# Transformer layers: pooling mixer, two attentions, MLPs and mixture of experts

A Trainium2 kernel in raw Bass, and a series of changes to it. Each change is traced through the code, then its result is given.

The kernel keeps the 256-token residual stream in SBUF and streams weights through a ring of four slots. The sync engine reloads a slot after a wait on `chunks_used`, and PE raises `chunks_used` with the last matmul that reads a chunk; `slot_loaded` tells PE that a chunk has landed. PE writes all products into the eight PSUM banks of `ps`, ScalarE applies `Exp`, `Ln`, `Relu` and scaled copies, and VectorE does normalisation, routing and gating. The expert stage runs 8 batches of 4 experts with 32 slots each, and repeats them in further passes while `n_most` exceeds the slots already served. Counting semaphores order all engines, and each engine follows its own instruction stream.

## The inputs

The reference program's inputs, by name, type and shape:

~~~text
x: float32 [1, 256, 1024]
pool_w: float32 [1, 4, 256, 256]
pool_scale: float32 [1, 1024]
w_q: float32 [1, 1024, 1024]
w_kv: float32 [1024, 2048]
kv_norm_g: float32 [1024]
w_o: float32 [1, 1024, 1024]
w_up: float32 [2, 1024, 4096]
w_down: float32 [2, 4096, 1024]
mix_pre_g: float32 [2, 1024]
mix_post_g: float32 [2, 1024]
mlp_pre_g: float32 [2, 1024]
mlp_post_g: float32 [2, 1024]
attn_norm_g_2: float32 [1, 1024]
w_in_2: float32 [1, 1024, 3072]
conv_w_2: float32 [1, 3, 512]
conv_out_g_2: float32 [1, 512]
q_norm_g_2: float32 [1, 64]
k_norm_g_2: float32 [1, 64]
lambda_q1_2: float32 [1, 64]
lambda_k1_2: float32 [1, 64]
lambda_q2_2: float32 [1, 64]
lambda_k2_2: float32 [1, 64]
attn_subln_g_2: float32 [1, 128]
w_out_2: float32 [1, 1024, 1024]
ffn_norm_g_2: float32 [1, 1024]
w_router_group_2: float32 [1, 1024, 4]
w_router_expert_2: float32 [1, 1024, 32]
w_exp_gate_2: float32 [1, 4, 8, 1024, 512]
w_exp_up_2: float32 [1, 4, 8, 1024, 512]
w_exp_down_2: float32 [1, 4, 8, 512, 1024]
~~~

## The kernel

This version passes the check below. Parts that the changes do not touch are left out, as marked.

~~~python
from contextlib import ExitStack
import concourse.bass as bass
import numpy as np
from concourse import mybir
P = 128
D = 1024
T = 256
TT = T // P
KD = D // P
FF = 4096
COLS = 512
EPS = 1e-6
NEG = -1e30
HEADS, DH = 16, 64
WINDOWS = (2, 4, 8, 16)
HEADS2, VD = 4, 128
LAM_INIT = 0.2
NG, NE = 4, 8
FE = 512
SLOTS = 32
BATCH = P // SLOTS
GROUPS = NG * NE // BATCH
PASSES = T // SLOTS
RING = 4
CHUNK = 4096
CPB = 12
ALU = mybir.AluOpType
ACT = mybir.ActivationFunctionType
F32 = mybir.dt.float32
I32 = mybir.dt.int32
AX = mybir.AxisListType
C_IDENT, C_NTRI, C_NONE, C_STRICT, C_CAUSAL, C_BEFORE, C_ONES, C_BLOCK, C_IOTA, C_RANK, C_END = (
# ... lines 33 to 54 left out
N_POOL = 0
N_MLP = (1, 25)
N_KV = 17
N_WO = 23
N_IN = 41
IN_BANKS = (4, 6, 2, 4, 6)
N_WOUT = 47
N_MOE = 49
PAIRS = RING // 2
PAIR_ITERS = FF // COLS // PAIRS
N_NORMS_PRE = 6
def build(nc, a, out):
    ctx = ExitStack()
    with ctx:
        def sb(name, shape, dt=F32):
            return ctx.enter_context(nc.sbuf_tensor(name, shape, dt))
        def sem(name):
            return ctx.enter_context(nc.semaphore(name))
# ... lines 73 to 106 left out
        ps = ctx.enter_context(nc.psum_tensor("ps", [P, 8, COLS], F32))
        acc = ps[:, 0:4, :].rearrange("p (t b) c -> p t (b c)", t=TT)
        def wk(b):
            return ps[:, 4 + b, :]
# ... lines 111 to 148 left out
        G = kbuf[:, 0:256].rearrange("p (s c) -> p s c", s=TT)
        Gw = kbuf[:, 256:512].rearrange("p (s c) -> p s c", s=TT)
        S = kbuf[:, 512:768]
# ... lines 152 to 248 left out
        N_LATE = 6 + 3 + 4 + 3 + 2 + 4 + 2
        EARLY = 16 * 2
        EARLY_ROWS = 16 * 3
        LATE = 16 * N_LATE
        block = ctx.enter_context(nc.Block())
        class Order:
            def __init__(self, eng, s):
                self.eng, self.s, self.base, self.n = eng, s, 0, 0
            def __call__(self, ins):
                self.n += 1
                ins.then_inc(self.s, 1)
                self.eng.wait_ge(self.s, self.base + self.n)
        def slot(n):
            return ring[:, n % RING, :]
        def kd_rows(w):
            return w.rearrange("(p k) n -> p k n", k=KD)
        def std_rows(w):
            return w.rearrange("(m p) n -> p m n", p=P)
        def chunk_source(n):
            if n == N_POOL:
                return a["pool_w"][0].rearrange("g (c p) d -> p (g c) d", p=P), 8, 256
            if N_KV <= n < N_KV + 6:
                w, c = [("w_kv", 0), ("w_kv", 1), ("w_q", 0), ("w_q", 1), ("w_kv", 2), ("w_kv", 3)][n - N_KV]
                src = a[w] if w == "w_kv" else a[w][0]
                return kd_rows(src)[:, :, c * COLS:(c + 1) * COLS], KD, COLS
            if N_WO <= n < N_WO + 2:
                return std_rows(a["w_o"][0])[:, 4 * (n - N_WO):4 * (n - N_WO) + 4, :], 4, D
            if N_IN <= n < N_IN + 6:
                c = [3, 4, 0, 2, 1, 5][n - N_IN]
                return kd_rows(a["w_in_2"][0])[:, :, c * COLS:(c + 1) * COLS], KD, COLS
            return std_rows(a["w_out_2"][0])[:, 4 * (n - N_WOUT):4 * (n - N_WOUT) + 4, :], 4, D
        @block.sync
        def _(sp):
            sp.dma_start(x[:, :, :], a["x"][0].rearrange("(s p) d -> p s d", p=P)).then_inc(x_loaded, 16)
            sp.dma_start(consts[:, :], a["consts"]).then_inc(early_loaded, 16)
            sp.dma_start(kbuf[:, :], a["poolm"]).then_inc(early_loaded, 16)
            def load(n, src, m, w):
                if n >= RING:
                    sp.wait_ge(chunks_used, n - RING + 1)
                sp.dma_start(slot(n)[:, 0:m * w].rearrange("p (m w) -> p m w", m=m), src)\
                  .then_inc(slot_loaded[n % RING], 16)
            def mlp(layer):
                up, down = kd_rows(a["w_up"][layer]), std_rows(a["w_down"][layer])
                n0 = N_MLP[layer]
                with sp.Fori(0, PAIR_ITERS) as i:
                    for j in range(PAIRS):
                        n = n0 + 2 * j
                        if n >= RING:
                            sp.wait_ge(chunks_used, i * RING + (n - RING + 1))
                        else:
                            sp.wait_ge(chunks_used, i * RING)
                        sp.dma_start(slot(n).rearrange("p (m w) -> p m w", m=KD),
                                     up[:, :, bass.ds(i * (PAIRS * COLS) + j * COLS, COLS)])\
                          .then_inc(slot_loaded[n % RING], 16)
                        if n + 1 >= RING:
                            sp.wait_ge(chunks_used, i * RING + (n + 1 - RING + 1))
                        else:
                            sp.wait_ge(chunks_used, i * RING)
                        sp.dma_start(slot(n + 1).rearrange("p (m w) -> p m w", m=4),
                                     down[:, bass.ds(i * (PAIRS * 4) + j * 4, 4), :])\
                          .then_inc(slot_loaded[(n + 1) % RING], 16)
            load(N_POOL, *chunk_source(N_POOL))
            mlp(0)
            for n in range(N_KV, N_WO + 2):
                load(n, *chunk_source(n))
            mlp(1)
            for n in range(N_IN, N_WOUT + 2):
                load(n, *chunk_source(n))
            gate = a["w_exp_gate_2"][0].rearrange("g e (p k) f -> p (g e) (k f)", k=KD)
            up = a["w_exp_up_2"][0].rearrange("g e (p k) f -> p (g e) (k f)", k=KD)
            down = a["w_exp_down_2"][0].rearrange("g e (m p) d -> m p (g e) d", p=P)
            def experts(g, it):
                for c in range(CPB):
                    n = N_MOE + c
                    sp.wait_ge(chunks_used, it * CPB + (n - RING + 1))
                    dst = slot(n).rearrange("p (j w) -> p j w", j=BATCH)
                    if c < 8:
                        w = gate if c < 4 else up
                        src = w[:, bass.ds(g * BATCH, BATCH), (c % 4) * 1024:(c % 4) * 1024 + 1024]
                    else:
                        src = down[c - 8][:, bass.ds(g * BATCH, BATCH), :]
                    sp.dma_start(dst, src).then_inc(slot_loaded[n % RING], 16)
            with sp.Fori(0, GROUPS) as g:
                experts(g, g)
            sp.wait_ge(most_ready, 1)
            n_most = sp.value_load(most[0:1, 0:1], min_val=0, max_val=T)
            with sp.Fori(1, PASSES) as b:
                with sp.If(n_most > b * SLOTS):
                    with sp.Fori(0, GROUPS) as g:
                        experts(g, b * GROUPS + g)
            sp.wait_ge(out_lo, 1)
            sp.dma_start(out[0, 0:P, :], outsb[:, 0, :]).then_inc(stored, 16)
            sp.wait_ge(out_hi, 1)
            sp.dma_start(out[0, P:T, :], outsb[:, 1, :]).then_inc(stored, 16)
            sp.wait_ge(stored, 32)
        @block.gpsimd
        def _(pool):
            def row(src, n):
                return src.partition_broadcast(n)
            nd = 0
            with nc.allow_non_contiguous_dma(reason="small gain vectors"):
# ... lines 350 to 352 left out
                for i, src in enumerate((a["mlp_pre_g"][0], a["kv_norm_g"], a["mix_pre_g"][1], a["mlp_pre_g"][1],
                                         a["attn_norm_g_2"][0], a["ffn_norm_g_2"][0])):
                    pool.dma_start(gains[:, i, :], src.rearrange("(p k) -> p k", k=KD)).then_inc(late_loaded, 16)
                    nd += 1
                for i, src in ((2, a["mlp_post_g"][0]), (3, a["mix_post_g"][1]), (4, a["mlp_post_g"][1])):
                    pool.dma_start(rows[:, i, :], row(src, P)).then_inc(late_loaded, 16)
                    nd += 1
                for i, src in ((0, a["q_norm_g_2"]), (1, a["k_norm_g_2"])):
                    for c in range(2):
                        pool.dma_start(qkg[64 * c:64 * c + 64, i:i + 1], src.rearrange("a d -> d a")).then_inc(late_loaded, 16)
                        nd += 1
                for i in range(3):
# ... lines 365 to 376 left out
        def mean_squares(pe, mm, i, bank):
            pe.wait_ge(sq2_ready, i + 1)
            for b in range(2):
                last = mm(ps[:, bank + b, :], blockmean, sq2[:, b * COLS:(b + 1) * COLS], start=True, stop=True)
            last.then_inc(ms2_done, 1)
        @block.tensor
        def _(pe):
            mm = nc.tensor.matmul
            def arrived(n, i=0):
                pe.wait_ge(slot_loaded[n % RING], i * 16 + 16 * (n // RING + 1))
            def transposes(turn):
                pe.wait_ge(h_ready, 2 * turn + 4)
                for b in range(4):
                    for k in (2 * b, 2 * b + 1):
                        for s in range(TT):
                            c = (k % 2) * T + s * P
                            last = nc.tensor.transpose(wk(b)[:, c:c + P], h[:, s, k:D:KD], ident)
                    last.then_inc(hT_banks, 1)
            def hT_arrived(turn):
                pe.wait_ge(hT_lo, turn + 1)
                pe.wait_ge(hT_hi, turn + 1)
            pe.wait_ge(early_loaded, EARLY)
            pe.wait_ge(h_ready, 2)
# ... lines 400 to 414 left out
            last.then_inc(chunks_used, 1)
            def mlp(layer, turn):
                transposes(turn)
                hT_arrived(turn)
                n0 = N_MLP[layer]
                with pe.Fori(0, PAIR_ITERS) as i:
                    for j in range(PAIRS):
                        n = n0 + 2 * j
                        arrived(n, i)
                        wu = slot(n).rearrange("p (k w) -> p k w", k=KD)
                        for f in range(4):
                            for k in range(KD):
                                last = mm(wk(f)[:, 0:T], wu[:, k, f * P:(f + 1) * P], hT[:, k, :],
                                          start=(k == 0), stop=(k == KD - 1))
                            last.then_inc(up_done if f < 3 else chunks_used, 1)
                        arrived(n + 1, i)
                        wd = slot(n + 1).rearrange("p (f w) -> p f w", f=4)
                        for f in range(4):
                            pe.wait_ge(sq_ready, i * (4 * PAIRS) + (32 * layer + 4 * j + f + 1))
                            for s in range(TT):
                                for half in range(2):
                                    last = mm(acc[:, s, half * COLS:(half + 1) * COLS], aT[:, f, s * P:(s + 1) * P],
                                              wd[:, f, half * COLS:(half + 1) * COLS],
                                              start=False, stop=False, skip_group_check=True)
                        last.then_inc(chunks_used, 1)
            def clear_acc():
                for s in range(TT):
                    for half in range(2):
                        mm(acc[:, s, half * COLS:(half + 1) * COLS], zero_t[:, 0:P], zero_t[:, 0:COLS],
                           start=True, stop=True)
# ... lines 445 to 450 left out
            for i in range(4):
# ... lines 452 to 455 left out
                for f in range(4):
# ... lines 457 to 459 left out
                    for k in range(KD):
                        last = mm(wk(f)[:, 0:T], w[:, k, f * P:(f + 1) * P], src[:, k, :], start=(k == 0), stop=(k == KD - 1))
                    last.then_inc(proj_done if f < 3 else chunks_used, 1)
            for i in range(2):
                n = N_KV + 4 + i
# ... lines 465 to 471 left out
            def zbank(i):
                return ps[:, i % 6, :]
            def scores(i):
                r, m = 64 * (i % 2), i // 2
                z = zbank(i)
                mm(z[:, 0:T], kT[r:r + 64, m, 0:P], qT[r:r + 64, m, :], start=True, stop=False, skip_group_check=True)
                mm(z[:, 0:P], ident, strict, start=False, stop=False, skip_group_check=True)
                mm(z[:, T:T + P], kT[r:r + 64, m, P:T], qT[r:r + 64, m, P:T], start=False, stop=False, skip_group_check=True)
                mm(z[:, T:T + P], ident, strict, start=False, stop=True, skip_group_check=True).then_inc(z_done, 1)
            def args(i):
                z, lp = zbank(i), att[:, 2, i % 3, :]
                pe.wait_ge(lp_ready, i + 1)
                mm(z[:, 0:T], ntri, lp[:, 0:T], start=False, stop=False, skip_group_check=True)
                mm(z[:, P:T], nones, lp[:, T:T + P], start=False, stop=False, skip_group_check=True)
                mm(z[:, T:T + P], ntri, lp[:, T:T + P], start=False, stop=True, skip_group_check=True).then_inc(arg_done, 1)
            def weighted(i):
                r, m = 64 * (i % 2), i // 2
                p = att[:, 3, i % 3, :]
                o = wk(2 + m % 2)[r:r + 64, 0:T]
                pe.wait_ge(prob_ready, i + 1)
                if m >= 2 and i % 2 == 0:
                    pe.wait_ge(oT_ready, m - 1)
                mm(o, v[:, 0, i * DH:(i + 1) * DH], p[:, 0:T], start=True, stop=False, skip_group_check=True)
                last = mm(o[:, P:T], v[:, 1, i * DH:(i + 1) * DH], p[:, T:T + P], start=False, stop=True, skip_group_check=True)
                if i % 2:
                    last.then_inc(o_done, 1)
            pe.wait_ge(proj_taken, 16)
            pe.wait_ge(v_taken, 4)
            for i in range(HEADS + 3):
# ... lines 501 to 506 left out
                if i >= 3:
                    weighted(i - 3)
            def project(n0):
                for i in range(2):
                    arrived(n0 + i)
                    w = slot(n0 + i).rearrange("p (m w) -> p m w", m=4)
                    for m in range(4):
                        for s in range(TT):
                            for half in range(2):
                                last = mm(acc[:, s, half * COLS:(half + 1) * COLS], mixT[:, 4 * i + m, s * P:(s + 1) * P],
                                          w[:, m, half * COLS:(half + 1) * COLS],
                                          start=(i == 0 and m == 0), stop=(i == 1 and m == 3))
                    last.then_inc(chunks_used, 1)
# ... lines 520 to 544 left out
            for s in range(TT):
                for k in range(KD):
                    last = mm(ps[:, s, :], hT[:, k, s * P:(s + 1) * P], w[:, k, :], start=(k == 0), stop=(k == KD - 1))
            last.then_inc(chunks_used, 1)
            mean_squares(pe, mm, 2, 2)
            def scores2(u):
                s, hd = u // 4, u % 4
                nk = (s + 1) * P
                for c in range(2):
                    mm(wk(2 * (u % 2) + c)[:, 0:nk], q2n[64 * c:64 * c + 64, hd, s * P:(s + 1) * P],
                       k2n[64 * c:64 * c + 64, hd, 0:nk], start=True, stop=False)
                for c in range(2):
                    last = mm(wk(2 * (u % 2) + c)[:, s * P:nk], ident, causal, start=False, stop=True)
                last.then_inc(s2_done, 1)
            def turn2(u):
                s = u // 4
                pe.wait_ge(a2_ready, u + 1)
                if u >= 2:
                    pe.wait_ge(a2T_ready, u - 1)
                for b in range(s + 1):
                    last = nc.tensor.transpose(ps[:, 2 + u % 2, b * P:(b + 1) * P], a2[:, u % 2, b * P:(b + 1) * P], ident)
                last.then_inc(a2T_done, 1)
            def out2(u):
                s, hd = u // 4, u % 4
                pe.wait_ge(a2T_ready, u + 1)
                for b in range(s + 1):
                    last = mm(ps[:, s, hd * VD:(hd + 1) * VD], a2T[:, u % 2, b * P:(b + 1) * P],
                              v2[:, b, hd * VD:(hd + 1) * VD], start=(b == 0), stop=(b == s))
                if hd == 3:
                    last.then_inc(o2_done, 1)
            pe.wait_ge(conv_gated, 1)
            pe.wait_ge(v2_ready, 2)
            pe.wait_ge(ms2_ready, 3)
            for u in range(8 + 2):
                if u < 8:
                    if u >= 2:
                        pe.wait_ge(e2_ready, 2 * (u - 1))
                    scores2(u)
                if 1 <= u < 9:
                    turn2(u - 1)
                if u >= 2:
                    out2(u - 2)
# ... lines 587 to 603 left out
                for half in range(2):
                    mm(acc[:, s, half * COLS:(half + 1) * COLS], ident, x[:, s, half * COLS:(half + 1) * COLS],
                       start=True, stop=True)
            pe.wait_ge(ind_ready, 1)
            mm(wk(1)[:, 0:32], before, ind[:, 0, :], start=True, stop=True)
            mm(wk(1)[:, 64:96], ones, ind[:, 0, :], start=True, stop=False)
            mm(wk(1)[:, 64:96], before, ind[:, 1, :], start=False, stop=True)
            mm(wk(1)[:, 128:160], ones, ind[:, 0, :], start=True, stop=False)
            mm(wk(1)[:, 128:160], ones, ind[:, 1, :], start=False, stop=True).then_inc(pos_done, 1)
            def experts(it, first):
                pe.wait_ge(G_ready, it + 1)
                pe.wait_ge(y_lo, it)
                pe.wait_ge(y_hi, it)
                for k in range(KD):
                    for s in range(TT):
                        last = mm(wk(2 + k // 4)[:, (k % 4) * P:(k % 4 + 1) * P], h[:, s, k:D:KD], G[:, s, :],
                                  start=(s == 0), stop=(s == TT - 1))
                    if k % 4 == 3:
                        last.then_inc(xg_done, 1)
                for s in range(TT):
                    last = nc.tensor.transpose(wk(0)[:, s * P:(s + 1) * P], Gw[:, s, :], ident)
                last.then_inc(S_done, 1)
                pe.wait_ge(xg_lo, it + 1)
                pe.wait_ge(xg_hi, it + 1)
                pe.wait_ge(S_ready, it + 1)
                for c in range(8):
                    arrived(N_MOE + c, it * (CPB // RING))
                    w = slot(N_MOE + c).rearrange("p (j k f) -> p j k f", j=BATCH, k=2)
                    for kk in range(2):
                        k = 2 * (c % 4) + kk
                        for j in range(BATCH):
                            q = slice(SLOTS * j, SLOTS * (j + 1))
                            last = mm(wk(c // 4)[q, :], xgT[:, k, q], w[:, j, kk, :], start=(k == 0), stop=(k == KD - 1))
                    last.then_inc(chunks_used, 1)
                pe.wait_ge(act_ready, it + 1)
                for f in range(4):
                    last = nc.tensor.transpose(wk(1)[:, f * P:(f + 1) * P], act_s[:, f * P:(f + 1) * P], ident)
                last.then_inc(actT_done, 1)
                pe.wait_ge(actT_ready, it + 1)
                for f in range(4):
                    arrived(N_MOE + 8 + f, it * (CPB // RING))
                    w = slot(N_MOE + 8 + f).rearrange("p (j d) -> p j d", j=BATCH)
                    for half in range(2):
                        for j in range(BATCH):
                            q = slice(SLOTS * j, SLOTS * (j + 1))
                            last = mm(wk(2 + half)[q, :], actT[:, f, q], w[:, j, half * COLS:(half + 1) * COLS],
                                      start=(f == 0), stop=(f == 3))
                    last.then_inc(chunks_used, 1)
                pe.wait_ge(y_lo, it + 1)
                pe.wait_ge(y_hi, it + 1)
                for s in range(TT):
                    for half in range(2):
                        last = mm(acc[:, s, half * COLS:(half + 1) * COLS], S[:, s * P:(s + 1) * P],
                                  ysb[:, half * COLS:(half + 1) * COLS], start=False, stop=False, skip_group_check=True)
            pe.wait_ge(most_ready, 1)
            n_most = pe.value_load(most[0:1, 0:1], min_val=0, max_val=T)
            with pe.Fori(0, GROUPS) as g:
                experts(g, True)
            with pe.Fori(1, PASSES) as b:
                with pe.If(n_most > b * SLOTS):
                    with pe.Fori(0, GROUPS) as g:
                        experts(b * GROUPS + g, False)
            mm(acc[:, 1, COLS:D], zero_t[:, 0:P], zero_t[:, 0:COLS], start=False, stop=True,
               skip_group_check=True).then_inc(moe_done, 1)
        @block.scalar
        def _(act):
            order = Order(act, act_order)
            fn = nc.scalar.activation
            def sum_squares(src, s):
                fn(junk[:, :], src, ACT.Square, accum_out=ss[:, s:s + 1]).then_inc(ss_ready, 1)
                act.wait_ge(ss_ready, turns[0] * 2 + s + 1)
            turns = [0]
            def rsqrt():
                act.wait_ge(ms_ready, turns[0] + 1)
                order(fn(lnv[:, :], ms[:, :], ACT.Ln))
                fn(r0[:, :], lnv[:, :], ACT.Exp, scale=-0.5).then_inc(r0_ready, 1)
                turns[0] += 1
            def pre_norm(x_count):
                for s in range(TT):
                    act.wait_ge(x_ready, x_count - 1 + s) if x_count else act.wait_ge(x_loaded, 16)
                    sum_squares(x[:, s, :], s)
                rsqrt()
            def post_norm(wait):
                wait()
                for s in range(TT):
                    sum_squares(acc[:, s, :], s)
                rsqrt()
            def take_hT(turn, gain, dst=hT):
                for k in range(4):
                    if k % 2 == 0:
                        act.wait_ge(hT_banks, 4 * turn + k // 2 + 1)
                    last = fn(dst[:, k, :], wk(k // 2)[:, (k % 2) * T:(k % 2) * T + T], ACT.Copy, scale=gains[:, gain, k:k + 1])
                return last
            pre_norm(0)
            act.wait_ge(early_loaded, EARLY)
            act.wait_ge(early_rows, EARLY_ROWS)
            for k in range(4):
                if k % 2 == 0:
                    act.wait_ge(yT_banks, k // 2 + 1)
                last = fn(hT[:, k, :], wk(k // 2)[:, (k % 2) * T:(k % 2) * T + T], ACT.Copy, scale=poolg[:, k:k + 1])
            last.then_inc(yT_lo, 1)
            for s in range(TT):
                act.wait_ge(scaled, s + 1)
                sum_squares(mg[:, s, :], s)
            rsqrt()
            act.wait_ge(late_loaded, LATE)
            def mlp(layer, turn, x_count):
                pre_norm(x_count)
                take_hT(turn, 0 if layer == 0 else 3).then_inc(hT_lo, 1)
                n0 = N_MLP[layer]
                with act.Fori(0, PAIR_ITERS) as i:
                    for j in range(PAIRS):
                        for f in range(4):
                            if f < 3:
                                act.wait_ge(up_done, i * (3 * PAIRS) + (24 * layer + 3 * j + f + 1))
                            else:
                                act.wait_ge(chunks_used, i * RING + (n0 + 2 * j + 1))
                            fn(rT[:, f, :], wk(f)[:, 0:T], ACT.Relu).then_inc(relu_ready, 1)
                post_norm(lambda: act.wait_ge(chunks_used, n0 + 16))
            mlp(0, 0, 2)
            pre_norm(4)
            take_hT(1, 1)
            take_hT(1, 2, mixT).then_inc(hT_lo, 1)
            for t in range(16):
# ... lines 728 to 730 left out
                else:
                    act.wait_ge(chunks_used, N_KV + i + 1)
                if i < 2:
                    fn(kT[:, t, :], wk(f)[:, 0:T], ACT.Copy).then_inc(proj_taken, 1)
                else:
                    fn(qT[:, t - 8, :], wk(f)[:, 0:T], ACT.Copy, scale=DH ** -0.5).then_inc(proj_taken, 1)
            for i in range(HEADS + 2):
                if i < HEADS:
                    act.wait_ge(absz_ready, i + 1)
                    order(fn(att[:, 1, i % 3, :], att[:, 0, i % 3, :], ACT.Exp))
                    fn(att[:, 1, i % 3, :], att[:, 1, i % 3, :], ACT.Ln, bias=1.0).then_inc(log_ready, 1)
                if i >= 2:
                    act.wait_ge(arg_done, i - 1)
                    fn(att[:, 3, (i - 2) % 3, :], ps[:, (i - 2) % 6, 0:384], ACT.Exp).then_inc(prob_ready, 1)
            post_norm(lambda: act.wait_ge(chunks_used, N_WO + 2))
            mlp(1, 2, 6)
            pre_norm(8)
            take_hT(3, 4).then_inc(hT_lo, 1)
            act.wait_ge(lam_dots, 1)
            fn(lam[:, 2:4], lam[:, 0:2], ACT.Exp).then_inc(lam_exp, 1)
            def wide_rsqrt(i):
                act.wait_ge(ms2_ready, i + 1)
                order(fn(wr0, wms, ACT.Ln))
                fn(wr0, wr0, ACT.Exp, scale=-0.5).then_inc(rw_ready, 1)
            for i in range(2):
                act.wait_ge(raw_ready, i + 1)
# ... lines 757 to 759 left out
                else:
                    act.wait_ge(chunks_used, N_IN + 3)
                    fn(xc.rearrange("p k t -> p (k t)"), ps[:, 2:4, :].rearrange("p b c -> p (b c)"), ACT.Copy).then_inc(xc_ready, 1)
                    wide_rsqrt(1)
            act.wait_ge(conv_gated, 1)
            fn(sq2, convy[:, :, :].rearrange("p k t -> p (k t)"), ACT.Square).then_inc(sq2_ready, 1)
            for s in range(TT):
                act.wait_ge(chunks_used, N_IN + 6)
                fn(v2[:, s, :], ps[:, s, :], ACT.Copy).then_inc(v2_ready, 1)
            wide_rsqrt(2)
            for u in range(8 + 1):
                if u < 8:
                    s = u // 4
                    nk = (s + 1) * P
                    act.wait_ge(nm_ready, u + 1)
                    for c in range(2):
                        fn(e2[:, u % 2, c, 0:nk], wk(2 * (u % 2) + c)[:, 0:nk], ACT.Exp, bias=st2[:, u % 2, c:c + 1],
                           accum_out=st2[:, u % 2, 2 + c:3 + c]).then_inc(e2_ready, 1)
                if u >= 1:
                    s = (u - 1) // 4
                    act.wait_ge(a2T_done, u)
                    fn(a2T[:, (u - 1) % 2, 0:(s + 1) * P], ps[:, 2 + (u - 1) % 2, 0:(s + 1) * P], ACT.Copy).then_inc(a2T_ready, 1)
            for s in range(TT):
                act.wait_ge(o2_done, s + 1)
                fn(sq2[:, s * COLS:(s + 1) * COLS], ps[:, s, :], ACT.Square).then_inc(o2sq_ready, 1)
            act.wait_ge(subms_ready, 1)
            order(fn(sub[:, 2, :], sub[:, 1, :], ACT.Ln))
            fn(sub[:, 3, :], sub[:, 2, :], ACT.Exp, scale=-0.5).then_inc(subr_ready, 1)
            for s in range(TT):
                act.wait_ge(o2T_done, s + 1)
# ... lines 790 to 792 left out
            act.wait_ge(gd_ready, 1)
            fn(small[:, 16:24], small[:, 8:16], ACT.Exp).then_inc(ge_ready, 1)
            act.wait_ge(dd_ready, 1)
            fn(small[:, 26:28], small[:, 24:26], ACT.Exp).then_inc(de_ready, 1)
            def experts(it):
                act.wait_ge(xg_done, it * 2 + 1)
                for k in range(4):
                    last = fn(xgT[:, k, :], wk(2)[:, k * P:(k + 1) * P], ACT.Copy, scale=gains[:, 5, k:k + 1])
                last.then_inc(xg_lo, 1)
                act.wait_ge(S_done, it + 1)
                fn(S, wk(0)[:, 0:T], ACT.Copy).then_inc(S_ready, 1)
                act.wait_ge(chunks_used, it * CPB + (N_MOE + 4))
                fn(act_e, wk(0), ACT.Exp, scale=-1.0).then_inc(ex_ready, 1)
                act.wait_ge(actT_done, it + 1)
                fn(actT.rearrange("p f c -> p (f c)"), wk(1), ACT.Copy).then_inc(actT_ready, 1)
                act.wait_ge(chunks_used, it * CPB + (N_MOE + 12))
                fn(ysb[:, 0:COLS], wk(2), ACT.Copy).then_inc(y_lo, 1)
            act.wait_ge(most_ready, 1)
            n_most = act.value_load(most[0:1, 0:1], min_val=0, max_val=T)
# ... lines 812 to 820 left out
        def _(dve):
# ... lines 822 to 825 left out
            def rsqrt():
                i = turns[0]
                dve.wait_ge(ss_ready, 2 * i + 2)
                ve.tensor_scalar(ms[:, :], ss[:, :], 1.0 / D, EPS, ALU.mult, ALU.add).then_inc(ms_ready, 1)
                dve.wait_ge(r0_ready, i + 1)
                order(ve.tensor_tensor(r1[:, :], r0[:, :], r0[:, :], ALU.mult))
                order(ve.scalar_tensor_tensor(r1[:, :], r1[:, :], -0.5, ms[:, :], ALU.mult, ALU.mult))
                order(ve.scalar_tensor_tensor(rstd[:, :], r1[:, :], 1.5, r0[:, :], ALU.add, ALU.mult))
                turns[0] += 1
            def normalise():
                rsqrt()
                for s in range(TT):
                    ve.tensor_scalar(h[:, s, :], x[:, s, :], rstd[:, s:s + 1], None, ALU.mult).then_inc(h_ready, 1)
            def add_to_x():
                rsqrt()
                for s in range(TT):
                    ve.scalar_tensor_tensor(x[:, s, :], mg[:, s, :], rstd[:, s:s + 1], x[:, s, :], ALU.mult, ALU.add)\
                      .then_inc(x_ready, 1)
                xs[0] += 2
                dve.wait_ge(x_ready, xs[0])
            def post_norm(row):
                for s in range(TT):
                    dve.wait_ge(ss_ready, 2 * turns[0] + s + 1)
                    order(ve.tensor_tensor(mg[:, s, :], acc[:, s, :], rows[:, row, :], ALU.mult))
                add_to_x()
            def take_hT(turn, gain, dst=hT):
                for k in range(4, 8):
                    if k % 2 == 0:
                        dve.wait_ge(hT_banks, 4 * turn + k // 2 + 1)
                    last = ve.tensor_scalar(dst[:, k, :], wk(k // 2)[:, (k % 2) * T:(k % 2) * T + T],
                                            gains[:, gain, k:k + 1], None, ALU.mult)
                return last
# ... lines 858 to 874 left out
            dve.wait_ge(late_loaded, LATE)
            def mlp(layer, turn):
                normalise()
                take_hT(turn, 0 if layer == 0 else 3).then_inc(hT_hi, 1)
                with dve.Fori(0, PAIR_ITERS) as i:
                    for j in range(PAIRS):
                        for f in range(4):
                            dve.wait_ge(relu_ready, i * (4 * PAIRS) + (32 * layer + 4 * j + f + 1))
                            ve.tensor_tensor(aT[:, f, :], rT[:, f, :], rT[:, f, :], ALU.mult).then_inc(sq_ready, 1)
                post_norm(2 if layer == 0 else 4)
# ... lines 885 to 888 left out
            for i in range(2):
                dve.wait_ge(chunks_used, N_KV + 5 + i)
                for s in range(TT):
                    ve.tensor_copy(v[:, s, i * COLS:(i + 1) * COLS], acc[:, s, i * COLS:(i + 1) * COLS]).then_inc(v_taken, 1)
            for i in range(HEADS + 4):
                if i < HEADS:
# ... lines 895 to 920 left out
            def wide_rsqrt(i, bank):
                dve.wait_ge(ms2_done, i + 1)
                ve.tensor_scalar(wms, ps[:, bank:bank + 2, :].rearrange("p b c -> p (b c)"), 1.0, EPS, ALU.mult, ALU.add)\
                  .then_inc(ms2_ready, 1)
                dve.wait_ge(rw_ready, i + 1)
                order(ve.tensor_tensor(wr1, wr0, wr0, ALU.mult))
                order(ve.scalar_tensor_tensor(wr1, wr1, -0.5, wms, ALU.mult, ALU.mult))
                order(ve.scalar_tensor_tensor(wr1, wr1, 1.5, wr0, ALU.add, ALU.mult))
            def raw(i):
                dve.wait_ge(chunks_used, N_IN + 1 + i)
                ve.tensor_copy((q2, k2)[i], ps[:, 4 + 2 * i:6 + 2 * i, :].rearrange("p b c -> p (b c)")).then_inc(raw_ready, 1)
            for i in range(2):
                raw(i)
# ... lines 934 to 953 left out
            wide_rsqrt(2, 2)
            for m in range(4):
                last = ve.scalar_tensor_tensor(mixT[:, m, :], convy[:, m, :], convg[:, m:m + 1], wr1[:, m * T:(m + 1) * T],
                                               ALU.mult, ALU.mult)
            last.then_inc(n2_ready, 1)
            for u in range(8 + 1):
                if u < 8:
                    nk = (u // 4 + 1) * P
                    dve.wait_ge(s2_done, u + 1)
                    ve.tensor_reduce(st2[:, u % 2, 0:2], ps[:, 4 + 2 * (u % 2):6 + 2 * (u % 2), 0:nk], AX.X, ALU.max,
                                     negate=True).then_inc(nm_ready, 1)
                if u >= 1:
                    w = u - 1
                    b, nk = w % 2, (w // 4 + 1) * P
                    dve.wait_ge(e2_ready, 2 * w + 2)
                    order(ve.reciprocal(st2[:, b, 4:6], st2[:, b, 2:4]))
                    order(ve.tensor_tensor(st2[:, b, 6:7], st2[:, b, 5:6], lam[:, 5:6], ALU.mult))
                    order(ve.tensor_scalar(e2[:, b, 0, 0:nk], e2[:, b, 0, 0:nk], st2[:, b, 4:5], None, ALU.mult))
                    ve.scalar_tensor_tensor(a2[:, b, 0:nk], e2[:, b, 1, 0:nk], st2[:, b, 6:7], e2[:, b, 0, 0:nk],
# ... lines 973 to 994 left out
            def piece(c, n, *shape):
                ap = small[:, c:c + n]
                if len(shape) == 2:
                    return ap.rearrange("p (a b) -> p a b", a=shape[0])
                if len(shape) == 3:
                    return ap.rearrange("p (a b c) -> p a b c", a=shape[0], b=shape[1])
                return ap
            def over(ap, n):
                return ap.unsqueeze(2).to_broadcast([P, ap.shape[1], n])
            LG = piece(64, 72, TT, 36)
# ... lines 1005 to 1018 left out
            order(ve.reciprocal(ggate, gsum))
            def first_max(dst, src, top, n):
                order(ve.tensor_tensor(dst, src, over(top, n), ALU.is_ge))
                r = rank[:, NE - n:NE].unsqueeze(1).to_broadcast([P, TT, n])
                order(ve.tensor_tensor(dst, dst, r, ALU.mult))
                order(ve.tensor_reduce(rr, dst, AX.X, ALU.max))
                order(ve.tensor_tensor(dst, dst, over(rr, n), ALU.is_equal))
# ... lines 1026 to 1052 left out
                                       cw[:, s, :].unsqueeze(1).to_broadcast([P, NG, NE]), ALU.mult))
            dve.wait_ge(pos_done, 1)
            pos = wk(1)[:, 0:128].rearrange("p (s e) -> p s e", s=TT)[:, :, 0:NG * NE]
            order(ve.scalar_tensor_tensor(posm[:, :, :], pos, 1.0, ind[:, :, :], ALU.add, ALU.mult))
            order(ve.tensor_scalar(posm[:, :, :], posm[:, :, :], -1.0, None, ALU.add))
            order(ve.tensor_reduce(mostf[:, :], wk(1)[:, 128:160], AX.X, ALU.max))
            ve.tensor_copy(most[:, :], mostf[:, :]).then_inc(most_ready, 1)
            order_base = order.n
            def experts(g, it):
                dve.wait_ge(S_done, it)
                for s in range(TT):
                    slots = slot_ids.unsqueeze(1).to_broadcast([P, BATCH, SLOTS])
                    e4 = posm[:, s, bass.ds(g * BATCH, BATCH)].unsqueeze(2).to_broadcast([P, BATCH, SLOTS])
                    w4 = comb[:, s, bass.ds(g * BATCH, BATCH)].unsqueeze(2).to_broadcast([P, BATCH, SLOTS])
                    g4 = G[:, s, :].rearrange("p (j c) -> p j c", j=BATCH)
                    order(ve.tensor_tensor(g4, slots, e4, ALU.is_equal))
                    last = ve.tensor_tensor(Gw[:, s, :].rearrange("p (j c) -> p j c", j=BATCH), g4, w4, ALU.mult)
                last.then_inc(G_ready, 1)
                dve.wait_ge(xg_done, it * 2 + 2)
                for k in range(4, 8):
                    last = ve.tensor_scalar(xgT[:, k, :], wk(3)[:, (k - 4) * P:(k - 3) * P], gains[:, 5, k:k + 1], None, ALU.mult)
                last.then_inc(xg_hi, 1)
                dve.wait_ge(ex_ready, it + 1)
                order(ve.tensor_scalar(act_d, act_e, 1.0, None, ALU.add))
                order(ve.reciprocal(act_r, act_d))
                order(ve.tensor_tensor(act_t, wk(0), act_r, ALU.mult))
                dve.wait_ge(chunks_used, it * CPB + (N_MOE + 8))
                ve.tensor_tensor(act_s, wk(1), act_t, ALU.mult).then_inc(act_ready, 1)
                dve.wait_ge(chunks_used, it * CPB + (N_MOE + 12))
                ve.tensor_copy(ysb[:, COLS:D], wk(3)).then_inc(y_hi, 1)
            PER = 5
            dve.wait_ge(most_ready, 1)
            n_most = dve.value_load(most[0:1, 0:1], min_val=0, max_val=T)
            with dve.Fori(0, GROUPS) as g:
                order.base, order.n = g * PER + order_base, 0
                experts(g, g)
                assert order.n == PER
            with dve.Fori(1, PASSES) as b:
                with dve.If(n_most > b * SLOTS):
                    ve.tensor_scalar(slot_ids, slot_ids, float(SLOTS), None, ALU.add).then_inc(slots_moved, 1)
                    with dve.Fori(0, GROUPS) as g:
                        order.base, order.n = (b * GROUPS + g) * PER + order_base, 0
                        dve.wait_ge(slots_moved, b)
                        experts(g, b * GROUPS + g)
            dve.wait_ge(moe_done, 1)
            ve.tensor_copy(outsb[:, 1, :], acc[:, 1, :]).then_inc(out_hi, 1)
_INS = ['x', 'pool_w', 'pool_scale', 'w_q', 'w_kv', 'kv_norm_g', 'w_o', 'w_up', 'w_down', 'mix_pre_g', 'mix_post_g',
        'mlp_pre_g', 'mlp_post_g', 'attn_norm_g_2', 'w_in_2', 'conv_w_2', 'conv_out_g_2', 'q_norm_g_2', 'k_norm_g_2',
        'lambda_q1_2', 'lambda_k1_2', 'lambda_q2_2', 'lambda_k2_2', 'attn_subln_g_2', 'w_out_2', 'ffn_norm_g_2',
        'w_router_group_2', 'w_router_expert_2', 'w_exp_gate_2', 'w_exp_up_2', 'w_exp_down_2']
def kernel(**inputs):
    import concourse.bacc as bacc
# ... lines 1105 to 1110 left out
    for name, arr in given.items():
        arrays[f"in_{name}"] = arr
        args[name] = nc.dram_tensor(f"in_{name}", arr.shape, mybir.dt.from_np(arr.dtype), kind="ExternalInput").ap()
    out = nc.dram_tensor("out_0", (1, T, D), F32, kind="ExternalOutput").ap()
# ... lines 1115 to 1118 left out
~~~

## The check

Each version is built for the chip and then run in the instruction-level simulator with its race detector on. The run must end, and the outputs must be finite and agree with the reference within bounds. A version can fail by a data race (a PSUM bank conflict among them), a semaphore race, a deadlock, NaN or inf, wrong values, a read of memory that it has not written, or a refusal by the build. The simulator fills memory that was never written with NaN and refuses most reads of bytes that still belong to an earlier tile.

## Change 1, to the kernel above

~~~diff
--- before.py
+++ after.py
@@ -610,10 +610,8 @@
             mm(wk(1)[:, 64:96], before, ind[:, 1, :], start=False, stop=True)
             mm(wk(1)[:, 128:160], ones, ind[:, 0, :], start=True, stop=False)
             mm(wk(1)[:, 128:160], ones, ind[:, 1, :], start=False, stop=True).then_inc(pos_done, 1)
-            def experts(it, first):
+            def experts(it):
                 pe.wait_ge(G_ready, it + 1)
-                pe.wait_ge(y_lo, it)
-                pe.wait_ge(y_hi, it)
                 for k in range(KD):
                     for s in range(TT):
                         last = mm(wk(2 + k // 4)[:, (k % 4) * P:(k % 4 + 1) * P], h[:, s, k:D:KD], G[:, s, :],
@@ -658,11 +656,11 @@
             pe.wait_ge(most_ready, 1)
             n_most = pe.value_load(most[0:1, 0:1], min_val=0, max_val=T)
             with pe.Fori(0, GROUPS) as g:
-                experts(g, True)
+                experts(g)
             with pe.Fori(1, PASSES) as b:
                 with pe.If(n_most > b * SLOTS):
                     with pe.Fori(0, GROUPS) as g:
-                        experts(b * GROUPS + g, False)
+                        experts(b * GROUPS + g)
             mm(acc[:, 1, COLS:D], zero_t[:, 0:P], zero_t[:, 0:COLS], start=False, stop=True,
                skip_group_check=True).then_inc(moe_done, 1)
         @block.scalar
@@ -694,6 +692,7 @@
                         act.wait_ge(hT_banks, 4 * turn + k // 2 + 1)
                     last = fn(dst[:, k, :], wk(k // 2)[:, (k % 2) * T:(k % 2) * T + T], ACT.Copy, scale=gains[:, gain, k:k + 1])
                 return last
+            act.preload_act_table_set("natural_log_exp_and_others")
             pre_norm(0)
             act.wait_ge(early_loaded, EARLY)
             act.wait_ge(early_rows, EARLY_ROWS)
@@ -1059,7 +1058,6 @@
             ve.tensor_copy(most[:, :], mostf[:, :]).then_inc(most_ready, 1)
             order_base = order.n
             def experts(g, it):
-                dve.wait_ge(S_done, it)
                 for s in range(TT):
                     slots = slot_ids.unsqueeze(1).to_broadcast([P, BATCH, SLOTS])
                     e4 = posm[:, s, bass.ds(g * BATCH, BATCH)].unsqueeze(2).to_broadcast([P, BATCH, SLOTS])
~~~

The change drops PE's waits on `y_lo` and `y_hi` at the head of `experts`, drops DVE's wait on `S_done`, and preloads an activation table set on the scalar engine. Two things are to be checked: whether PE has finished reading `G` and `Gw` before DVE rewrites them for the next batch, and whether `wk(2)` and `wk(3)` are copied into `ysb` before the next batch's matmuls overwrite them.

DVE writes `G` and `Gw` at the head of `experts(g, it)`. PE reads them in the batch's gather matmuls and in the transposes of `Gw[:, s, :]`, both ahead of its chunk loops. DVE leaves a batch only after `dve.wait_ge(chunks_used, it * CPB + (N_MOE + 12))`. For batch `it - 1` that is 12(it - 1) + 61, a count PE posts with the last down-projection matmul of that batch. The Trainium skill's page "TensorE: Matmul & The Clock Gate" states that matmuls start and complete in program order, so this count covers every read of both tiles. At `it` = 0 the dropped wait asked for 0.

ACT copies `wk(2)` into `ysb` and posts `y_lo`; DVE copies `wk(3)` and posts `y_hi`, once per batch each. Before its closing `S` matmuls PE runs `pe.wait_ge(y_lo, it + 1)` and `pe.wait_ge(y_hi, it + 1)`. In batch `it - 1` these ask for `it`, exactly what the dropped head waits asked, and PE passes them before it issues batch `it`. The preload line names no buffer and no semaphore.

Verdict: it passes the check.

Result: the version passed the check.

## Change 2, to the kernel above

~~~diff
--- before.py
+++ after.py
@@ -551,10 +551,10 @@
                 s, hd = u // 4, u % 4
                 nk = (s + 1) * P
                 for c in range(2):
-                    mm(wk(2 * (u % 2) + c)[:, 0:nk], q2n[64 * c:64 * c + 64, hd, s * P:(s + 1) * P],
+                    mm(wk(2 * c + u % 2)[:, 0:nk], q2n[64 * c:64 * c + 64, hd, s * P:(s + 1) * P],
                        k2n[64 * c:64 * c + 64, hd, 0:nk], start=True, stop=False)
                 for c in range(2):
-                    last = mm(wk(2 * (u % 2) + c)[:, s * P:nk], ident, causal, start=False, stop=True)
+                    last = mm(wk(2 * c + u % 2)[:, s * P:nk], ident, causal, start=False, stop=True)
                 last.then_inc(s2_done, 1)
             def turn2(u):
                 s = u // 4
@@ -773,7 +773,7 @@
                     nk = (s + 1) * P
                     act.wait_ge(nm_ready, u + 1)
                     for c in range(2):
-                        fn(e2[:, u % 2, c, 0:nk], wk(2 * (u % 2) + c)[:, 0:nk], ACT.Exp, bias=st2[:, u % 2, c:c + 1],
+                        fn(e2[:, u % 2, c, 0:nk], wk(2 * c + u % 2)[:, 0:nk], ACT.Exp, bias=st2[:, u % 2, c:c + 1],
                            accum_out=st2[:, u % 2, 2 + c:3 + c]).then_inc(e2_ready, 1)
                 if u >= 1:
                     s = (u - 1) // 4
@@ -960,7 +960,7 @@
                 if u < 8:
                     nk = (u // 4 + 1) * P
                     dve.wait_ge(s2_done, u + 1)
-                    ve.tensor_reduce(st2[:, u % 2, 0:2], ps[:, 4 + 2 * (u % 2):6 + 2 * (u % 2), 0:nk], AX.X, ALU.max,
+                    ve.tensor_reduce(st2[:, u % 2, 0:2], ps[:, 4 + u % 2:8:2, 0:nk], AX.X, ALU.max,
                                      negate=True).then_inc(nm_ready, 1)
                 if u >= 1:
                     w = u - 1
@@ -1059,6 +1059,7 @@
             ve.tensor_copy(most[:, :], mostf[:, :]).then_inc(most_ready, 1)
             order_base = order.n
             def experts(g, it):
+                if_first = it
                 dve.wait_ge(S_done, it)
                 for s in range(TT):
                     slots = slot_ids.unsqueeze(1).to_broadcast([P, BATCH, SLOTS])
@@ -1090,9 +1091,9 @@
             with dve.Fori(1, PASSES) as b:
                 with dve.If(n_most > b * SLOTS):
                     ve.tensor_scalar(slot_ids, slot_ids, float(SLOTS), None, ALU.add).then_inc(slots_moved, 1)
+                    dve.wait_ge(slots_moved, b)
                     with dve.Fori(0, GROUPS) as g:
                         order.base, order.n = (b * GROUPS + g) * PER + order_base, 0
-                        dve.wait_ge(slots_moved, b)
                         experts(g, b * GROUPS + g)
             dve.wait_ge(moe_done, 1)
             ve.tensor_copy(outsb[:, 1, :], acc[:, 1, :]).then_inc(out_hi, 1)
~~~

The change swaps the bank numbering of the score tiles to `wk(2 * c + u % 2)` in writer and readers, and hoists the `slots_moved` wait above the group loop. Two things are to be checked: whether `tensor_reduce` and the `Exp` read, for each `u` and `c`, the bank that `scores2` wrote, and whether every read of `slot_ids` in a pass follows that pass's update.

`wk(b)` is `ps[:, 4 + b, :]`, so `scores2(u)` now writes bank 4 + 2c + u % 2: banks 4 and 6 for even `u`, 5 and 7 for odd. The slice `ps[:, 4 + u % 2:8:2, 0:nk]` takes the same two banks in the order c = 0, 1, so column c of `st2[:, u % 2, 0:2]` is the negated maximum of c's own scores. The `Exp` reads `wk(2 * c + u % 2)` with that column as bias. `scores2(u)` reuses the pair of `u - 2`, and PE first waits for `e2_ready` at 2(u - 1), which counts two `Exp` for each of 0 to u - 2, each behind its `tensor_reduce` through `nm_ready`. `turn2` and `out2` stay in banks 0 to 3.

DVE adds 32 to `slot_ids` once per pass and posts `slots_moved`. `n_most > b * SLOTS` true for b is true for every smaller b, so the update of pass b brings the count to b. `dve.wait_ge(slots_moved, b)` now stands between that update and the group loop. The count never falls, so one wait covers all 8 groups. `if_first = it` is never used.

Verdict: it passes the check.

Result: the version passed the check.

## Change 3, on top of change 1

~~~diff
--- before.py
+++ after.py
@@ -290,23 +290,21 @@
             def mlp(layer):
                 up, down = kd_rows(a["w_up"][layer]), std_rows(a["w_down"][layer])
                 n0 = N_MLP[layer]
-                with sp.Fori(0, PAIR_ITERS) as i:
-                    for j in range(PAIRS):
-                        n = n0 + 2 * j
-                        if n >= RING:
+                def turn(i, first):
+                    for j in range(2 * PAIRS):
+                        n = n0 + j
+                        if not first or n >= RING:
                             sp.wait_ge(chunks_used, i * RING + (n - RING + 1))
+                        if j % 2 == 0:
+                            dst = slot(n).rearrange("p (m w) -> p m w", m=KD)
+                            src = up[:, :, bass.ds(i * (PAIRS * COLS) + j // 2 * COLS, COLS)]
                         else:
-                            sp.wait_ge(chunks_used, i * RING)
-                        sp.dma_start(slot(n).rearrange("p (m w) -> p m w", m=KD),
-                                     up[:, :, bass.ds(i * (PAIRS * COLS) + j * COLS, COLS)])\
-                          .then_inc(slot_loaded[n % RING], 16)
-                        if n + 1 >= RING:
-                            sp.wait_ge(chunks_used, i * RING + (n + 1 - RING + 1))
-                        else:
-                            sp.wait_ge(chunks_used, i * RING)
-                        sp.dma_start(slot(n + 1).rearrange("p (m w) -> p m w", m=4),
-                                     down[:, bass.ds(i * (PAIRS * 4) + j * 4, 4), :])\
-                          .then_inc(slot_loaded[(n + 1) % RING], 16)
+                            dst = slot(n).rearrange("p (m w) -> p m w", m=4)
+                            src = down[:, bass.ds(i * (PAIRS * 4) + j // 2 * 4, 4), :]
+                        sp.dma_start(dst, src).then_inc(slot_loaded[n % RING], 16)
+                turn(0, True)
+                with sp.Fori(1, PAIR_ITERS) as i:
+                    turn(i, False)
             load(N_POOL, *chunk_source(N_POOL))
             mlp(0)
             for n in range(N_KV, N_WO + 2):
~~~

The change peels the first turn off the sync engine's `mlp` loop and gives every later load the wait `i * RING + (n - RING + 1)` on `chunks_used`. Two things are to be checked: whether each wait value covers PE's last read of the slot being overwritten, including where `n` is below `RING`, and whether each slot still receives the `up` or `down` columns that PE expects there.

Each MLP turn loads four chunks, one per slot, so turn `i` loads chunk 4i + n into slot n % 4. That slot's earlier occupant is chunk 4i + n - 4, and PE has posted `chunks_used` 4i + n - 3 times once it is read, which is `i * RING + (n - RING + 1)`. In layer 0, n runs from 1 to 4. In turn 0, slots 1 to 3 are empty and n = 4 waits for 1, the pool chunk. In turn 1, n = 1 waits for 2, so chunk 1 has been read. In layer 1, n starts at 25 and turn 0 waits for 22 to 25, covering chunks 21 to 24. The Trainium skill's page "TensorE: Matmul & The Clock Gate" has matmuls complete in order, so the count on the last matmul covers the chunk's other reads.

For even `j` the source is `up` from column 1024i + 512(j // 2); for odd `j` it is `down` from block 8i + 4(j // 2). PE's pair p reads `up` in slot `n0 + 2p` and `down` in the next slot, so `j` = 2p and 2p + 1 match. Each slot still gets one load per turn, which is what `arrived` counts.

Verdict: it passes the check.

Result: the version passed the check.

## Change 4, to the kernel above

This one passes the check and is taken as given; later changes start from it.

~~~diff
--- before.py
+++ after.py
@@ -574,7 +574,6 @@
                     last.then_inc(o2_done, 1)
             pe.wait_ge(conv_gated, 1)
             pe.wait_ge(v2_ready, 2)
-            pe.wait_ge(ms2_ready, 3)
             for u in range(8 + 2):
                 if u < 8:
                     if u >= 2:
@@ -1059,6 +1058,7 @@
             ve.tensor_copy(most[:, :], mostf[:, :]).then_inc(most_ready, 1)
             order_base = order.n
             def experts(g, it):
+                if_first = it
                 dve.wait_ge(S_done, it)
                 for s in range(TT):
                     slots = slot_ids.unsqueeze(1).to_broadcast([P, BATCH, SLOTS])
@@ -1090,9 +1090,9 @@
             with dve.Fori(1, PASSES) as b:
                 with dve.If(n_most > b * SLOTS):
                     ve.tensor_scalar(slot_ids, slot_ids, float(SLOTS), None, ALU.add).then_inc(slots_moved, 1)
+                    dve.wait_ge(slots_moved, b)
                     with dve.Fori(0, GROUPS) as g:
                         order.base, order.n = (b * GROUPS + g) * PER + order_base, 0
-                        dve.wait_ge(slots_moved, b)
                         experts(g, b * GROUPS + g)
             dve.wait_ge(moe_done, 1)
             ve.tensor_copy(outsb[:, 1, :], acc[:, 1, :]).then_inc(out_hi, 1)
~~~

## Change 5, on top of change 4

~~~diff
--- before.py
+++ after.py
@@ -574,6 +574,7 @@
                     last.then_inc(o2_done, 1)
             pe.wait_ge(conv_gated, 1)
             pe.wait_ge(v2_ready, 2)
+            pe.wait_ge(ms2_ready, 3)
             for u in range(8 + 2):
                 if u < 8:
                     if u >= 2:
@@ -736,7 +737,7 @@
             for i in range(HEADS + 2):
                 if i < HEADS:
                     act.wait_ge(absz_ready, i + 1)
-                    order(fn(att[:, 1, i % 3, :], att[:, 0, i % 3, :], ACT.Exp))
+                    order(fn(att[:, 1, i % 3, :], att[:, 0, i % 3, :], ACT.Exp, scale=-1.0))
                     fn(att[:, 1, i % 3, :], att[:, 1, i % 3, :], ACT.Ln, bias=1.0).then_inc(log_ready, 1)
                 if i >= 2:
                     act.wait_ge(arg_done, i - 1)
@@ -772,7 +773,7 @@
                     nk = (s + 1) * P
                     act.wait_ge(nm_ready, u + 1)
                     for c in range(2):
-                        fn(e2[:, u % 2, c, 0:nk], wk(2 * (u % 2) + c)[:, 0:nk], ACT.Exp, bias=st2[:, u % 2, c:c + 1],
+                        fn(e2[:, u % 2, c, 0:nk], wk(u % 2)[:, c * T:c * T + nk], ACT.Exp, bias=st2[:, u % 2, c:c + 1],
                            accum_out=st2[:, u % 2, 2 + c:3 + c]).then_inc(e2_ready, 1)
                 if u >= 1:
                     s = (u - 1) // 4
~~~

The change restores PE's wait on `ms2_ready`, adds `scale=-1.0` to the `Exp` over `att[:, 0]`, and makes the `Exp` that fills `e2` read `wk(u % 2)` at column offset `c * T`. Two things are to be checked: whether `att[:, 0]` holds values whose negation is the exponent the following `Ln` needs, and whether the columns read for `e2` hold the scores `scores2` wrote.

`scores(i)` adds `strict` to both diagonal blocks of `z`, `z[:, 0:P]` and `z[:, T:T + P]`, and the mask value is `NEG = -1e30`. `att[:, 0]` arrives under `absz_ready`, so it carries the magnitude of `z` with some sign. `Exp` followed by `Ln` with `bias=1.0` forms ln(1 + exp(.)). In the version it starts from, `Exp` takes `att[:, 0]` unscaled; a positive sign would give exp(1e30) at every masked entry, so the stored value is -|z|, already the exponent that `Ln` needs. With `scale=-1.0` the argument becomes +|z|, 1e30 at masked entries, and fp32 `Exp` returns inf there. This happens at i = 0, the first head.

`scores2(u)` writes columns `0:nk` of `wk(2 * (u % 2) + c)`, so `u` = 0 fills banks 4 and 5. The changed `Exp` reads `wk(u % 2)` from column 256c: at `u` = 0, c = 1 it takes bank 4, columns 256 to 383, which `scores2(0)` does not write. This is a second fault. ACT's queue reaches it only after the whole `for i in range(HEADS + 2)` loop, so the inf in `att` is met first.

Verdict: it produces NaN or inf.

Result: the version produced NaN or inf.

~~~text
NonfiniteError: dt.float32@att_set:[[4608, 128], [1, 384]]_acted has 16512 nonfinite elements, 33.59375%
~~~
